# Forward pass of a three-layer transformer with several kinds of attention

A Trainium2 kernel in Tile, and a series of changes to it. Each change is traced through the code, then its result is given.

The kernel is a list of `Step` objects that `run` emits one after another, with `pump` streaming weights ahead of them. Each weight unit goes by DMA into one of seven `w_raw` buffers and, unless it is marked raw, is converted into a high and a low `F32R` part in `w_hi` and `w_lo` (three buffers each), and `mm3` multiplies with three matmuls. PSUM is split into three tags of whole banks: `b` with three slots, `acc` with four and `gv` with one. In the last layer the attention stages are queued in `slots`, and the steps of `slots[i]` are emitted right after the projection step `main[i]`. Tile derives the waits between engines from the accesses to each tile, and a tile holds its slot until its last reader is done.

## The inputs

The reference program's inputs, by name, type and shape:

~~~text
x: float32 [1, 256, 1024]
c: float32 [1, 1024]
mod_w: float32 [2, 1024, 6144]
mod_b: float32 [2, 6144]
norm_mix: float32 [2, 1024]
norm_ffn: float32 [2, 1024]
ffn_w_in: float32 [2, 1024, 5632]
ffn_w_out: float32 [2, 2816, 1024]
a_w_in: float32 [1, 1024, 4096]
a_w_out: float32 [1, 1024, 1024]
a_lb: float32 [1, 1024]
a_out_norm: float32 [1, 128]
kv_norm: float32 [1024]
kv_mod_w: float32 [1024, 2048]
kv_mod_b: float32 [2048]
kv_w: float32 [1024, 2048]
b_w_q: float32 [1, 1024, 1024]
b_w_o: float32 [1, 1024, 1024]
b_rel_bias: float32 [1, 320, 16]
final_norm: float32 [1024]
attn_pre_norm_2: float32 [1, 1024]
attn_post_norm_2: float32 [1, 1024]
ffn_pre_norm_2: float32 [1, 1024]
ffn_post_norm_2: float32 [1, 1024]
w_in_2: float32 [1, 1024, 2700]
w_out_2: float32 [1, 1024, 1024]
nsa_cmp_pos_k_2: float32 [1, 32, 64]
nsa_cmp_w1_k_2: float32 [1, 32, 64, 128]
nsa_cmp_b1_k_2: float32 [1, 128]
nsa_cmp_w2_k_2: float32 [1, 128, 64]
nsa_cmp_pos_v_2: float32 [1, 32, 64]
nsa_cmp_w1_v_2: float32 [1, 32, 64, 128]
nsa_cmp_b1_v_2: float32 [1, 128]
nsa_cmp_w2_v_2: float32 [1, 128, 64]
diff_lambda_q1_2: float32 [1, 32]
diff_lambda_k1_2: float32 [1, 32]
diff_lambda_q2_2: float32 [1, 32]
diff_lambda_k2_2: float32 [1, 32]
diff_subln_2: float32 [1, 64]
swa_sinks_2: float32 [1, 4]
ffn_w_gate_2: float32 [1, 1024, 4096]
ffn_w_up_2: float32 [1, 1024, 4096]
ffn_conv_w_2: float32 [1, 3, 4096]
ffn_conv_b_2: float32 [1, 4096]
ffn_w_down_2: float32 [1, 4096, 1024]
~~~

## The kernel

This version passes the check below. Parts that the changes do not touch are left out, as marked.

~~~python
import math
from contextlib import ExitStack
import numpy as np
import concourse.bass as bass
import concourse.tile as tile
from concourse import mybir
from concourse._compat import with_exitstack
F32 = mybir.dt.float32
F32R = mybir.dt.float32r
I32 = mybir.dt.int32
AF = mybir.ActivationFunctionType
OP = mybir.AluOpType
AX = mybir.AxisListType
P = 128
D = 1024
KT = 8
S = 256
FFN = 2816
DFF = 4096
EPS = 1e-6
MASKED = -1e30
LEVELS = (64, 32, 16, 8, 4, 2, 1)
NF = 5
NG = 6
RAW_BUFS = 7
WT_BUFS = 3
AHEAD = 2
UNIT = 1088
DEV = None
def _tables():
    s = np.arange(P)[:, None]
    t = np.arange(P)[None, :]
    ident = np.eye(P, dtype=np.float32)
    mean_d = np.full((P, P), 1.0 / D, np.float32)
    mean_h = np.full((P, P), 1.0 / P, np.float32)
    mean_64 = np.where(s // 64 == t // 64, 1.0 / 64, 0.0).astype(np.float32)
    def level(h):
        r = (t // (2 * h)) * 2 * h + h - 1
        up = t > r
        return np.where(up, (s > r) & (s <= t), (s > t) & (s <= r)).astype(np.float32)
    lv = {h: level(h) for h in LEVELS}
    suf = (s > t).astype(np.float32)
    pre = (s <= t).astype(np.float32)
    span = [suf, lv[64], lv[32], lv[16], lv[8], lv[4], lv[2], lv[1], pre, lv[64], lv[32], lv[16]]
    span = np.concatenate(span, 1)
    si, ti = s % 32, t[:, :32]
    pair = []
    for h in LEVELS[2:]:
        pair.append((si // (2 * h) == ti // (2 * h)) & (si % (2 * h) < h) & (ti % (2 * h) >= h))
    pair.append(si == ti)
    pair = np.concatenate(pair, 1).astype(np.int32)
    q = np.arange(P)[:, None]
    k = np.arange(S)[None, :]
    dist0 = q - k[:, :P]
    dist1 = q + P - k
    dist = np.concatenate([dist0, dist1], 1).astype(np.float32)
    causal = np.where(dist >= 0, dist, -MASKED).astype(np.float32)
    window = np.where((dist >= 0) & (dist < 128), dist, -MASKED).astype(np.float32)
    slopes = _slopes(1)
    end = np.arange(15) * 16 + 31
    tok = np.arange(2)[None, :, None] * P + np.arange(P)[:, None, None]
    ok = (end[None, None, :] <= tok)
    cb = np.zeros((P, 2, 2, 2, 15), np.float32)
    for e in range(2):
        for p in range(2):
            b = (-slopes[2 * p + e] * (tok - end).astype(np.float32)).astype(np.float32)
            cb[:, e, p] = np.where(ok, b, MASKED)
    early = np.concatenate([ident, mean_d], 1)
    late = np.concatenate([mean_h, mean_64, causal, window, cb.reshape(P, -1),
                           ok.astype(np.float32).reshape(P, -1), ident[::-1], np.tile(np.eye(32, dtype=np.float32)[:, :15], (4, 1))], 1)
    return early, span, pair, late
def _slopes(mixer):
    sl = np.power(np.float32(2.0), np.arange(1, 17, dtype=np.float32) * np.float32(-8.0 / 16))
    return sl[mixer::4].astype(np.float32)
class Unit:
    def __init__(self, k, w, pieces, raw=False):
        self.k, self.w, self.pieces, self.raw_only = k, w, pieces, raw
        self.raw = self.hi = self.lo = None
class Step:
    def __init__(self, fn, units=(), cost=1.0):
        self.fn, self.units, self.cost, self.before = fn, list(units), cost, None
def weave(main, side, start=0.0, end=1.0):
    if not side:
        return list(main)
    total = sum(s.cost for s in main)
    side_total = sum(s.cost for s in side)
    out, done, j, sdone = [], 0.0, 0, 0.0
    for m in main:
        while j < len(side) and done >= total * (start + (end - start) * sdone / side_total):
            out.append(side[j])
            sdone += side[j].cost
            j += 1
        out.append(m)
        done += m.cost
    out.extend(side[j:])
    return out
@with_exitstack
def kernel_body(ctx: ExitStack, tc: tile.TileContext, x, c, mod_w, mod_b, norm_mix, norm_ffn,
                      ffn_w_in, ffn_w_out, a_w_in, a_w_out, a_lb, a_out_norm, kv_norm, kv_mod_w,
                      kv_mod_b, kv_w, b_w_q, b_w_o, b_rel_bias, final_norm, attn_pre_norm_2,
                      attn_post_norm_2, ffn_pre_norm_2, ffn_post_norm_2, w_in_2, w_out_2,
                      nsa_cmp_pos_k_2, nsa_cmp_w1_k_2, nsa_cmp_b1_k_2, nsa_cmp_w2_k_2,
                      nsa_cmp_pos_v_2, nsa_cmp_w1_v_2, nsa_cmp_b1_v_2, nsa_cmp_w2_v_2,
                      diff_lambda_q1_2, diff_lambda_k1_2, diff_lambda_q2_2, diff_lambda_k2_2,
                      diff_subln_2, swa_sinks_2, ffn_w_gate_2, ffn_w_up_2, ffn_conv_w_2,
                      ffn_conv_b_2, ffn_w_down_2, t_early, t_span, t_pair, t_late, out):
    nc = tc.nc
    PE, DV, SC, GP, SY = nc.tensor, nc.vector, nc.scalar, nc.gpsimd, nc.sync
    PE, DV, SC, GP, SY = [DEV.wrap(e) if DEV else e for e in (PE, DV, SC, GP, SY)]
    cst = ctx.enter_context(tc.tile_pool(name="cst", bufs=1))
    big = ctx.enter_context(tc.tile_pool(name="big", bufs=1))
    wts = ctx.enter_context(tc.tile_pool(name="wts", bufs=1))
    wk = ctx.enter_context(tc.tile_pool(name="wk", bufs=2))
    phase = {}
    ps = ctx.enter_context(tc.tile_pool(name="ps", bufs=1, space=bass.MemoryType.PSUM))
    ctx.enter_context(tc.manual_schedule())
    def slot(i, dt=F32, w=2048):
        return big.tile([P, w], dt, name=f"s{i}", tag=f"s{i}", bufs=1)
    def bank(tag="b", bufs=3):
        return ps.tile([P, 512], F32, name="pb_" + tag, tag=tag, bufs=bufs)
    def acc_bank():
        return bank("acc", 4)
    def open_phase(name):
        if "cm" in phase:
            phase["cm"].__exit__(None, None, None)
        phase["cm"] = tc.tile_pool(name=name, bufs=2, reuse_waits="tile")
        phase["p"] = phase["cm"].__enter__()
    def ph(w, name, bufs=2, dt=F32, tag=None):
        return phase["p"].tile([P, w], dt, name=name, tag=tag or name, bufs=bufs)
    def small(w, name, bufs=2, dt=F32):
        return wk.tile([P, w], dt, name=name, tag=name, bufs=bufs)
    def exp_tables():
        SC.preload_act_table_set("natural_log_exp_and_others")
    units = []
    state = {"pos": 0, "dma": 0, "conv": 0, "conv_w": 0, "used_w": 0, "look": -1}
    consumed = []
    def emit_dma(u):
        u.raw = wts.tile([P, UNIT], F32, name="w_raw", tag="w_raw", bufs=RAW_BUFS)[:, :u.k * u.w]
        u.raw = u.raw.rearrange("p (k w) -> p k w", k=u.k)
        for c0, w, ap, *pr in u.pieces:
            p0, p1 = pr or (0, P)
            SY.dma_start(u.raw[p0:p1, :, c0:c0 + w], ap)
    def emit_conv(u):
        n = u.k * u.w
        hi = wts.tile([P, UNIT], F32R, name="w_hi", tag="w_hi", bufs=WT_BUFS)[:, :n]
        lo = wts.tile([P, UNIT], F32R, name="w_lo", tag="w_lo", bufs=WT_BUFS)[:, :n]
# ... lines 147 to 151 left out
    def pump():
        while True:
            moved = False
            i = state["dma"]
            if i < len(units) and (i < RAW_BUFS or consumed[i - RAW_BUFS]):
                emit_dma(units[i])
                state["dma"] += 1
                moved = True
            j = state["conv"]
            if j < state["dma"]:
                u = units[j]
                if u.raw_only:
                    state["conv"] += 1
                    moved = True
                elif state["conv_w"] <= state["used_w"] + AHEAD and j <= state["pos"] + state["look"]:
                    emit_conv(u)
                    consumed[j] = True
                    state["conv"] += 1
                    state["conv_w"] += 1
                    moved = True
            if not moved:
                return
    def run(steps):
        for st in steps:
            units.extend(st.units)
        consumed.extend([False] * len(units))
        pos = 0
        for st in steps:
            pump()
            for u in st.units:
                assert units[pos] is u and state["conv"] > pos
                pos += 1
            state["pos"] = pos
            DEV and DEV.step(st)
            if st.before:
                st.before()
            st.fn(*st.units)
            for i, u in enumerate(st.units):
                if u.raw_only:
                    consumed[pos - len(st.units) + i] = True
                else:
                    state["used_w"] += 1
    def unit_A(w, r0, c0, k=4, width=256):
        ap = w[r0:r0 + k * P, c0:c0 + width].rearrange("(k p) m -> p k m", p=P)
        return Unit(k, width, [(0, width, ap)])
    def unit_row(w, r0):
        ap = w[r0:r0 + P, :].rearrange("(k p) m -> p k m", p=P)
        return Unit(1, D, [(0, D, ap)])
    def unit_gemv(w, r0, c0):
        ap = w[r0:r0 + P, c0:c0 + D].rearrange("(k p) m -> p k m", p=P)
        return Unit(1, D, [(0, D, ap)], raw=True)
    def mm3(o, whi, wlo, xhi, xlo, start, stop):
        PE.matmul(o, lhsT=whi, rhs=xhi, start=start, stop=False, skip_group_check=True)
        PE.matmul(o, lhsT=whi, rhs=xlo, start=False, stop=False, skip_group_check=True)
        PE.matmul(o, lhsT=wlo, rhs=xhi, start=False, stop=stop, skip_group_check=True)
    def lin_A(w, c0, act, evac, alloc=bank):
        box = {}
        def half(i, u):
# ... lines 210 to 213 left out
            for k in range(4):
                for m in range(2):
                    mm3(p[:, 256 * m:256 * m + 256], u.hi[:, k, P * m:P * m + P], u.lo[:, k, P * m:P * m + P],
                        xhi[:, 4 * i + k], xlo[:, 4 * i + k], i == 0 and k == 0 and m == 0, i == 1 and k == 3)
            if i == 1:
                evac(p)
        return [Step(lambda u: half(0, u), [unit_A(w, 0, c0)], 2.6),
                Step(lambda u: half(1, u), [unit_A(w, 512, c0)], 2.6)]
    def lin_B(w, c0, act, evac):
        box = {}
        def quarter(i, u):
# ... lines 225 to 227 left out
            for b in range(2):
                for k in range(2):
                    mm3(box["p"][b], xhi[:, 2 * i + k, P * b:P * b + P], xlo[:, 2 * i + k, P * b:P * b + P],
                        u.hi[:, k], u.lo[:, k], i == 0 and k == 0, i == 3 and k == 1)
            if i == 3:
                evac(box["p"])
        return [Step(lambda u, i=i: quarter(i, u), [unit_A(w, 256 * i, c0, 2, 512)], 2.6) for i in range(4)]
    def acc_pairs(acc, u, k_hi, k_lo, js, start, stop):
        for j in js:
            for m in (2 * j, 2 * j + 1):
                mm3(acc[j][:, 256 * (m % 2):256 * (m % 2) + 256], u.hi[:, 0, P * m:P * m + P],
                    u.lo[:, 0, P * m:P * m + P], k_hi, k_lo, start and m % 2 == 0, stop)
    def out_proj(w, ks, operand, evac, nlast=2):
        box = {}
        def first(i, u):
            if i == 0:
                box["a"] = [acc_bank() for _ in range(4)]
            hi, lo = operand(ks[i])
            acc_pairs(box["a"], u, hi, lo, range(4), i == 0, False)
# ... lines 247 to 256 left out
    early = cst.tile([P, 256], F32, name="early")
    ident, mean_d = early[:, 0:128], early[:, 128:256]
    crow = cst.tile([KT, P], F32, name="crow")
    va = cst.tile([P, P], F32, name="va")
    vb = cst.tile([P, P], F32, name="vb")
    vc = cst.tile([P, P], F32, name="vc")
    va_t = cst.tile([P, P], F32, name="va_t")
    vb_t = cst.tile([P, P], F32, name="vb_t")
    vc_t = cst.tile([P, P], F32, name="vc_t")
    modT = [cst.tile([P, 48], F32, name="mod0"), cst.tile([P, 48], F32, name="mod1")]
    kvmodT = cst.tile([P, 16], F32, name="kvmod")
    crep = cst.tile([P, KT, 32], F32, name="crep")
    ca = cst.tile([P, KT], F32, name="ca")
    ones = cst.tile([P, 32], F32, name="ones")
    x_ss = cst.tile([P, 6], F32, name="x_ss")
    epsc = cst.tile([P, 1], F32, name="epsc")
    cols = cst.tile([P, 80], F32, name="cols")
    w2c = cst.tile([P, 192], F32, name="w2c")
    pos_r = cst.tile([32, P], F32, name="pos_r")
    pos_t = cst.tile([P, 32], F32, name="pos_t")
    lam_v = cst.tile([P, 128], F32, name="lam_v")
    lam_s = cst.tile([P, 4], F32, name="lam_s")
    sinks_b = cst.tile([P, 4], F32, name="sinks_b")
    sinks_8 = cst.tile([P, 4], F32, name="sinks_8")
# ... lines 281 to 302 left out
    vb_rows = off
    def vcol(n):
        o, r, _ = VB[n]
        return vb_t[:, o:o + r]
# ... lines 307 to 309 left out
    hbox = {}
    def hT():
        return hbox["h"]
    x_tok = [slot(5 + i)[:, :D] for i in range(2)]
    def load_early():
        SY.dma_start(crow, rows(c))
        SY.dma_start(early, t_early)
        for b in range(2):
            SC.dma_start(x_tok[b], x[0, P * b:P * b + P, :])
        SC.dma_start(va[0:96], rows(mod_b))
        SC.dma_start(va[96:112], rows(norm_mix))
        SC.dma_start(va[112:128], rows(norm_ffn))
        DV.memset(epsc, EPS)
        DV.memset(ones, 1.0)
# ... lines 324 to 342 left out
    def square(src, w=512):
        sq = small(512, "sq", 3)
        SC.activation(sq[:, :w], src, AF.Square)
        return sq
# ... lines 347 to 372 left out
    def stat_mm(st, sq, j, n=4):
        for m in range(2):
            PE.matmul(st[:, 0:256], lhsT=mean_d, rhs=sq[:, 256 * m:256 * m + 256], start=j == 0 and m == 0,
                      stop=j == n - 1 and m == 1)
    def rstd_of(st, w=256, name="rstd", bufs=2):
        r = small(512, name, bufs)[:, :w]
        SC.activation(r, st, AF.Ln, bias=epsc, scale=1.0)
        SC.activation(r, r, AF.Exp, scale=-0.5)
        return r
    def vec_prep():
        p = bank()
        PE.transpose(p[:, 0:P], va, ident)
        DV.tensor_copy(va_t, p[:, 0:P])
    def vec_prep2():
# ... lines 387 to 401 left out
        DV.tensor_scalar(neg_lam, neg_lam, -lam0, None, op0=OP.add)
    def gemv_fin(s, dst, bias):
        p = bank()
        for i in range(2):
            PE.transpose(p[:, P * i:P * i + P], s[:, P * i:P * i + P], ident)
        src = p[:, 0:256].rearrange("p (i j r) -> p j i r", i=2, j=4)[:, :, :, 0]
        DV.tensor_add(dst.rearrange("p (j i) -> p j i", j=4), src, bias.rearrange("p (j i) -> p j i", j=4))
    def gemv(w, c0, dst, bias):
        box = {}
        def acc(k, u):
# ... lines 412 to 421 left out
        return st + [Step(lambda: gemv_fin(box["s"], dst, bias), [], 0.5)]
    def gemv_v(w, c0, dst, bias):
        box = {}
        def acc(k, u):
# ... lines 426 to 441 left out
    def gemv_mod(layer, i, gemv=gemv):
        return gemv(mod_w[layer], D * i, modT[layer][:, 8 * i:8 * i + 8], modb[layer][:, 8 * i:8 * i + 8])
    def mod(layer, i):
        return modT[layer][:, 8 * i:8 * i + 8]
    def a_col(dst, gain, sc):
        DV.scalar_tensor_tensor(dst, sc, 1.0, gain, op0=OP.add, op1=OP.mult)
    ubox = {}
    def apply(*args):
        for _ in apply_parts(*args):
            pass
    def apply_parts(tag, slots, A, B, rstd, lag=0, k0=0, k1=KT):
        if k0 == 0:
            hi = slot(slots[0], F32R).rearrange("p (k t) -> p k t", k=KT)
# ... lines 455 to 477 left out
    def act(tag):
        return lambda: ubox[tag]
    def stat_lag(j, stats):
        for i in ((), (), (0,), (1, 2), (3,))[j]:
            for st in stats:
                stat_mm(st["p"], st[i], i)
    def barrier(stat, then, fill):
        def f():
            stat_lag(4, [stat])
            stat["r"] = rstd_of(stat["p"][:, 0:256])
            then()
        return fill[:2] + [Step(f)] + fill[2:]
    def late_fin(groups, lag=2):
# ... lines 491 to 498 left out
        return out + ends
    def residual(gate, stat, tables=False):
        def evac(j, p):
            for m in range(2):
# ... lines 503 to 515 left out
    def start_c():
        c_prep()
# ... lines 518 to 542 left out
        def unit(n):
            ap = mod_w[0][256 * n:256 * n + 256, D * i + 512 * h:D * i + 512 * h + 512]
            return Unit(2, 512, [(0, 512, ap.rearrange("(k p) m -> p k m", p=P))], raw=True)
# ... lines 546 to 559 left out
    LATE = 3 * P + 2 * 384 + 120 + 30 + 15
    late = cst.tile([P, LATE], F32, name="late")
# ... lines 562 to 587 left out
    T = {}
# ... lines 589 to 599 left out
        def ev_q(p, j=j):
            SC.activation(T["q"][:, 2 * j:2 * j + 2].rearrange("p k t -> p (k t)"), p, AF.Silu)
        qg.append(lin_A(wa, 256 * j, act("u0"), ev_q, acc_bank))
    for j in range(4):
        def ev_g(p, j=j):
            SC.activation(T["sg"][:, 2 * j:2 * j + 2].rearrange("p k t -> p (k t)"), p, AF.Silu)
# ... lines 606 to 626 left out
        def ev_v(pp, j=j):
            for b in range(2):
                SC.copy(T["v"][b][:, 512 * j:512 * j + 512], pp[b])
        v_steps += lin_B(wa, 2048 + 512 * j, act("u0"), ev_v)
    LF, X, AB, A1, CB, OP_ = {}, {}, {}, {}, {}, {}
    def hg_load():
        exp_tables()
        DV.tensor_copy(tab["m"], tab["raw"])
# ... lines 635 to 740 left out
    def hg_n(p):
# ... lines 742 to 753 left out
        DV.tensor_sub(lo, o, hi.bitcast(F32))
    def S_(f, *a, cost=1.0):
        return Step(lambda: f(*a), [], cost)
    hg = [S_(hg_load), S_(hg_lf, 0), v_steps[0], S_(hg_lf, 1), v_steps[1], S_(hg_t, 0), v_steps[2],
# ... lines 758 to 788 left out
    def apply_ffn(tag, slots, layer, stat, off_col):
        def f():
            if layer == 0:
                open_phase("mid")
            A = cols[:, off_col:off_col + 8]
# ... lines 794 to 796 left out
    def ffn(w_gate, c_gate, w_up, c_up, w_out, rounds, u, gated, hidden, down, down_last, mid=None):
        HB = {}
        gu = []
        for r in range(rounds):
            def ev_gate(p, r=r):
                HB[r] = gated(r, p)
            def ev_up(p, r=r):
                HB[r] = hidden(HB[r], p)
            gate, up = lin_A(w_gate, c_gate + 256 * r, u, ev_gate), lin_A(w_up, c_up + 256 * r, u, ev_up)
            if mid:
                up[0].before = lambda r=r: mid(HB[r])
            gu.append(gate + up)
        box = {}
        def dn(r, i, un):
            if r == 0 and i == 0:
                box["a"] = [acc_bank() for _ in range(4)]
            hi, lo = HB[r]
            down(box["a"], un, hi[:, i], lo[:, i], r == 0 and i == 0)
        def dn_last(ua, ub):
            down_last(box["a"], (ua, ub), HB[rounds - 1])
        st = list(gu[0])
        for r in range(1, rounds):
            st += gu[r]
            for i in range(2):
                st.append(Step(lambda un, r=r, i=i: dn(r - 1, i, un), [unit_row(w_out, 256 * (r - 1) + P * i)], 2.6))
        st.append(Step(dn_last, [unit_row(w_out, 256 * (rounds - 1) + P * i) for i in range(2)], 5.2))
        return st
    def split_hidden(hid):
        hi = ph(512, "hhi", 2, F32R)
        lo = ph(512, "hlo", 2, F32R)
# ... lines 827 to 829 left out
    def swi_gate(r, g):
        sg = small(512, "sig", 2)
        SC.activation(sg, g, AF.Silu)
        return sg
    def mul_hidden(z, u):
        DV.tensor_mul(z, z, u)
        return split_hidden(z)
    def down_T(acc, un, hi, lo, start):
        acc_pairs(acc, un, hi, lo, range(4), start, False)
    def down_T_last(evac):
        def f(acc, us, h):
            for j in range(4):
                for i in range(2):
                    acc_pairs(acc, us[i], h[0][:, i], h[1][:, i], [j], False, i == 1)
                evac(j, acc[j])
        return f
    stB, stC, stD = {}, {}, {}
    A_ = {}
# ... lines 848 to 850 left out
    def unit_bias(i):
        rb = b_rel_bias[0]
        n = P if i < 3 else 64
        src = bass.AP(tensor=rb.tensor, offset=rb.offset + (1 + 64 * i) * 16, ap=[[16, n], [D, 1], [1, D]])
        return Unit(1, D, [(0, D, src, 0, n)], raw=True)
# ... lines 856 to 881 left out
    def u1_part(i):
        if i == 0:
            A_["u1"] = apply_parts("u1", (3, 4), cols[:, 48:56], mod(1, 0), stB["r"], 1)
        next(A_["u1"], None)
# ... lines 886 to 888 left out
        def ev_v1(pp, j=j):
            for b in range(2):
                SC.copy(A_["v"][b][:, 512 * j:512 * j + 512], pp[b])
# ... lines 892 to 896 left out
        def ev_k(p, j=j):
            A_["k", j] = ph(512, "lk", 2)
            SC.copy(A_["k", j], p)
        def ev_q1(p, j=j):
            A_["q", j] = ph(512, "lq", 2)
            SC.activation(A_["q", j], p, AF.Copy, scale=0.125)
# ... lines 903 to 910 left out
    def add_max(t, mx, i, bs, b0, b1, init=-3e38):
        for blk, (cs, bias) in enumerate(((slice(0, P), b0), (slice(P, 384), b1))):
            DV.tensor_tensor_reduce(t[:, i, cs], bs[i][:, cs], bias, op0=OP.add, op1=OP.max, scale=1.0, scalar=init,
                                    accum_out=mx[:, 2 * blk + i:2 * blk + i + 1])
    def softmax_max(mx, scale, sinks=None):
        DV.tensor_scalar(mx, mx, -scale, None, op0=OP.mult)
        se = None
# ... lines 918 to 921 left out
        return mx, se
    def softmax_exp(t, mxse, scale):
        mx, se = mxse
        sm = small(4, "sm", 4)
# ... lines 926 to 953 left out
    def pv(o, pt, v0, v1, start, stop):
        PE.matmul(o, lhsT=v0, rhs=pt[:, 0:S], start=start, stop=False, skip_group_check=True)
        PE.matmul(o[:, P:S], lhsT=v1, rhs=pt[:, S:384], start=False, stop=stop, skip_group_check=True)
    def split_pair(o, hi, lo):
        SC.copy(hi, o)
        DV.tensor_sub(lo, o, hi.bitcast(F32))
# ... lines 960 to 969 left out
    def l1_exp(p):
        t, mx = A_["t", p]
        A_["t", p] = t, softmax_exp(t, mx, 1.0)
    def l1_fin(p):
        t, s = A_["t", p]
        scale_rows(t, softmax_inv(s))
        A_["t", p] = t
    def l1_tr(p):
        A_["pt", p] = [transpose_p(A_["t", p], e, DV.tensor_copy if e else None) for e in range(2)]
# ... lines 979 to 1007 left out
    B_ = {}
    DQ_SCALE = float(np.float32(32 ** -0.5))
    SL = [_slopes(i) for i in range(4)]
    stE, stF = {}, {}
    def final_residual(j, p):
# ... lines 1013 to 1034 left out
        stat_lag(j, [stD, stE])
    def b2_start():
        s3, s4, s5 = slot(3), slot(4), slot(5)
        for i, n in enumerate(("mq", "mk", "nq", "dq")):
# ... lines 1039 to 1048 left out
        B_["lo"] = slot(7, F32R).rearrange("p (k t) -> p k t", k=KT)
    def b2_scale():
        stat_lag(4, [stD, stE])
        open_phase("b2")
# ... lines 1053 to 1058 left out
        B_["r1"], B_["r2"] = r1, r2
    def b2_cols():
        p = bank()
        for b in range(2):
# ... lines 1063 to 1065 left out
    def b2_res(j):
        for k in (2 * j, 2 * j + 1):
            DV.scalar_tensor_tensor(hT()[:, k], hT()[:, k], vcol("final_norm")[:, k:k + 1], B_["r1"], op0=OP.mult,
                                    op1=OP.mult)
# ... lines 1070 to 1115 left out
    def scaled(dst, src):
        n = src.shape[-1] // S
        DV.tensor_mul(dst.rearrange("p (m t) -> p m t", m=n), src.rearrange("p (m t) -> p m t", m=n),
                      B_["r2"][:, None, :].to_broadcast([P, n, S]))
    def ev_pair(name):
        def f(p):
            scaled(B_[name].rearrange("p m t -> p (m t)"), p[0])
        return f
    def ev_v2(name):
        def f(p):
            for b in range(2):
                SC.activation(B_[name][:, b], p[b], AF.Identity, scale=B_["r2c"][:, b:b + 1])
        return f
    def ev_u5(p):
        scaled(B_["ncc"], p[0][:, 0:256])
        scaled(B_["nks"], p[0][:, 256:512])
        scaled(B_["nkw"], p[1][:, 0:256])
    def ev_sk(p):
        scaled(B_["sk0"], p[0][:, 0:256])
        scaled(B_["sk1"], p[0][:, 256:512])
# ... lines 1136 to 1153 left out
    p_sk = lin_At([(2444, 64), (2444, 64), (2508, 64), (2508, 64)], ev_sk)
    def alibi(key, table, slopes, scale):
        B_["ab", key] = []
        for i in range(2):
            bt = ph(384, "alibi", 4)
            GP.tensor_scalar(bt, table, float(-slopes[i] / np.float32(scale)), 1.0, op0=OP.mult, op1=OP.mult)
            B_["ab", key].append(bt)
    def add_alibi(bs, key, scale, sinks=None, sinks8=None):
        t = ph(768, "att", 4).rearrange("p (i c) -> p i c", i=2)
        mx = small(4, "mx", 4)
# ... lines 1164 to 1167 left out
    def head_rows(q_, e, n=64):
        return q_[n * e:n * e + n]
    def tr2(key):
        B_["pt", key] = [transpose_p(B_["t", key], e, DV.tensor_copy if e else None) for e in range(2)]
    def finish_pair(o, k):
        split_pair(o, B_["hi"][:, k], B_["lo"][:, k])
    def m_sc(p):
        bs = at_scores([head_rows(B_["mq"][:, p], e) for e in range(2)],
                       [head_rows(B_["mk"][:, p], e) for e in range(2)], bank if p else acc_bank)
        B_["t", ("m", p)] = add_alibi(bs, ("m", p), 0.125)
    def m_ex(p):
        t, mx = B_["t", ("m", p)]
        B_["t", ("m", p)] = t, softmax_exp(t, mx, 0.125)
    def ms_fin(kind, p):
        t, s = B_["t", (kind, p)]
        scale_rows(t, softmax_inv(s))
        B_["t", (kind, p)] = t
# ... lines 1185 to 1191 left out
    def d_sc(p):
        bs = at_scores([head_rows(B_["dq"][:, p], i, 32) for i in range(4)],
                       [head_rows(B_["dk"][:, p], i, 32) for i in range(4)])
        B_["t", ("d", p)] = add_alibi([bs[0], bs[2]], ("d", p), DQ_SCALE) + \
            add_alibi([bs[1], bs[3]], ("d", p), DQ_SCALE)
    def d_ex(p):
        ta, ma, tb, mb = B_["t", ("d", p)]
        B_["t", ("d", p)] = ta, tb, softmax_exp(ta, ma, DQ_SCALE), mb
    def d_ex2(p):
        ta, tb, sa, mb = B_["t", ("d", p)]
        B_["t", ("d", p)] = ta, tb, sa, softmax_exp(tb, mb, DQ_SCALE)
    def d_fin(p):
# ... lines 1204 to 1207 left out
        B_["t", ("d", p)] = ta, tb, rb
    def d_mix(p):
        ta, tb, rb = B_["t", ("d", p)]
        for b in range(2):
            for i in range(2):
                cs = slice(0, P) if b == 0 else slice(P, 384)
                DV.scalar_tensor_tensor(ta[:, i, cs], tb[:, i, cs], rb[:, 2 * b + i:2 * b + i + 1], ta[:, i, cs],
                                        op0=OP.mult, op1=OP.add)
        B_["t", ("d", p)] = ta
    def d_pv(p):
# ... lines 1218 to 1223 left out
        B_["dsq", p] = square(o[:, 0:S], S)
    def d_norm(p):
        st = bank()
        PE.matmul(st[:, 0:S], lhsT=mean_64, rhs=B_["dsq", p][:, 0:S], start=True, stop=True)
        r = rstd_of(st[:, 0:S])
        t = small(512, "sig", 2)[:, 0:S]
        DV.scalar_tensor_tensor(t, B_["do", p][:, 0:S], cols[:, 72:73], r, op0=OP.mult, op1=OP.mult)
        finish_pair(t, 4 + p)
    def c_x():
        xp = ph(1024, "cx", 1)
        GP.memset(xp, 0.0)
        xp = xp.rearrange("p (l n) -> p l n", l=32)
        B_["xp"] = xp
        xv = B_["ncc"].rearrange("p (n l) -> p l n", l=16)
        for i in range(2):
            DV.tensor_add(xp[:, 16 * i:16 * i + 16, 0:15], xv[:, :, i:i + 15],
                          pos_t[:, 16 * i:16 * i + 16, None].to_broadcast([P, 16, 15]))
        B_["hid"] = [bank("gv", 1), acc_bank()]
    def c_hid(j, u):
        for l in range(8):
            g = l % 4
            for e in range(2):
                PE.matmul(B_["hid"][e][32 * g:32 * g + 32, 0:P], lhsT=B_["xp"][64 * e:64 * e + 64, 8 * j + l, :],
                          rhs=u.raw[64 * e:64 * e + 64, l, :], start=j == 0 and l < 4, stop=j == 3 and l >= 4,
                          tile_position=(64 * e, 32 * g), skip_group_check=True)
    def unit_w1(j):
        u = Unit(8, P, [], raw=True)
        for e, w in ((0, nsa_cmp_w1_k_2), (1, nsa_cmp_w1_v_2)):
            u.pieces.append((0, P, w[0, 8 * j:8 * j + 8].rearrange("l d f -> d l f"), 64 * e, 64 * e + 64))
        return u
    def c_copy():
        for e in range(2):
            g = ph(P, "cg", 2)
            DV.tensor_copy(g, B_["hid"][e][:, 0:P])
            B_["hid"][e] = g
    def c_sum():
        b = bank()
        for e in range(2):
            g = B_["hid"][e]
            PE.matmul(b[:, 16 * e:16 * e + 15], lhsT=g, rhs=pick15, start=True, stop=True)
        B_["hsum"] = b
    def c_act():
        B_["hT"] = ph(32, "chid", 1).rearrange("p (e n) -> p e n", e=2)
        for e, n in enumerate(("b1_k", "b1_v")):
            SC.activation(B_["hT"][:, e, 0:15], B_["hsum"][:, 16 * e:16 * e + 15], AF.Gelu_apprx_tanh, bias=vcol(n))
        exp_tables()
    def c_kv():
        b = bank()
        PE.matmul(b[:, 0:15], lhsT=w2c[:, 0:128], rhs=B_["hT"][:, 0, 0:15], start=True, stop=True)
        PE.matmul(b[0:15, 64:128], lhsT=B_["hT"][:, 1, 0:15], rhs=w2c[:, 128:192], start=True, stop=True)
        B_["kc"] = ph(16, "kc", 1)
        B_["vc"] = ph(64, "vc", 1)
        DV.tensor_copy(B_["kc"][:, 0:15], b[:, 0:15])
        DV.tensor_copy(B_["vc"][0:15], b[0:15, 64:128])
    def c_sc():
        bs = [bank(), bank()]
        for p in range(2):
            for b in range(2):
                for e in range(2):
                    PE.matmul(bs[e][:, 30 * p + 15 * b:30 * p + 15 * b + 15],
                              lhsT=B_["nq"][64 * e:64 * e + 64, p, P * b:P * b + P],
                              rhs=B_["kc"][64 * e:64 * e + 64, 0:15], start=True, stop=True)
        s = ph(120, "csc", 1)
        for e in range(2):
            DV.scalar_tensor_tensor(s[:, 60 * e:60 * e + 60], bs[e][:, 0:60], 0.125, cmp_bias[:, 60 * e:60 * e + 60],
                                    op0=OP.mult, op1=OP.add)
        s8 = s.rearrange("p (g n) -> p g n", g=8)
        m8 = small(8, "m8", 1)
        r8 = small(8, "r8", 1)
        DV.tensor_reduce(m8, s8, axis=AX.X, op=OP.max)
        DV.tensor_sub(s8, s8, m8[:, :, None].to_broadcast([P, 8, 15]))
        SC.activation(s, s, AF.Exp)
        s4 = s.rearrange("p (g b n) -> p g b n", g=4, b=2)
        ok = cmp_ok.rearrange("p (b n) -> p b n", b=2)[:, None].to_broadcast([P, 4, 2, 15])
        DV.tensor_mul(s4, s4, ok)
        DV.tensor_reduce(r8, s8, axis=AX.X, op=OP.add)
        DV.tensor_scalar(r8, r8, 1e-30, None, op0=OP.max)
        DV.reciprocal(r8, r8)
        r4 = r8.rearrange("p (e q b) -> p e q b", e=2, q=2)
        for e in range(2):
# ... lines 1304 to 1306 left out
        B_["cp"] = s8
    def c_tr():
        B_["cpt"] = ph(1024, "cpt", 1)
        for e in range(2):
# ... lines 1311 to 1313 left out
            SC.copy(B_["cpt"][0:15, 512 * e:512 * e + 512], b[0:15])
    def n_sc(it):
        p, j = it
        k_ = B_["nks" if j == 1 else "nkw"]
        bs = at_scores([head_rows(B_["nq"][:, p], e) for e in range(2)], [head_rows(k_, e) for e in range(2)])
        B_["t", ("n", it)] = add_alibi(bs, ("n", p), 0.125)
    def n_ex(it):
        p, j = it
        t, mx = B_["t", ("n", it)]
        B_["t", ("n", it)] = t, softmax_exp(t, mx, 0.125)
    def n_fin(it):
        p, j = it
        t, s = B_["t", ("n", it)]
# ... lines 1327 to 1330 left out
        B_["t", ("n", it)] = t
    def n_pv(it):
        p, j = it
        if j == 2:
# ... lines 1335 to 1337 left out
        for e in range(2):
            pv(o[64 * e:64 * e + 64, 0:S], B_["pt", ("n", it)][e], B_["v6"][:, 0, c0:c0 + 64],
               B_["v6"][:, 1, c0:c0 + 64], j == 2, False)
    def n_end(p):
        o = B_["no", p]
        for e in range(2):
# ... lines 1344 to 1347 left out
    def s_sc(p):
        k_ = B_["sk0" if p == 0 else "sk1"]
        bs = at_scores([head_rows(B_["sq"][:, p], e) for e in range(2)], [head_rows(k_, e) for e in range(2)])
        B_["t", ("s", p)] = add_alibi(bs, ("s", p), 0.125, sinks_b[:, 2 * p:2 * p + 2], sinks_8[:, 2 * p:2 * p + 2])
    def s_ex(p):
        t, mx = B_["t", ("s", p)]
        B_["t", ("s", p)] = t, softmax_exp(t, mx, 0.125)
    def s_pv(p):
# ... lines 1356 to 1360 left out
        finish_pair(o[:, 0:S], 6 + p)
    def ab_step(it):
        kind, p = it
        if kind == "n":
            p, j = p
            if j == 1:
                return
        n = {"m": 0, "n": 1, "d": 2, "s": 3}[kind]
        alibi((kind, p), window if kind == "s" else causal, SL[n][2 * p:2 * p + 2],
              DQ_SCALE if kind == "d" else 0.125)
    def f2_evac(j, p):
        B_["y", j] = p
# ... lines 1373 to 1376 left out
        stat_lag(j, [stF])
    proj = out_proj(w_out_2[0], [2, 3, 4, 5, 6, 7, 0, 1], lambda k: (B_["hi"][:, k], B_["lo"][:, k]), f2_evac, 1)
    def f2_start():
        stat_lag(4, [stF])
        r = rstd_of(stF["p"][:, 0:256])
        hi = slot(1, F32R).rearrange("p (k t) -> p k t", k=KT)
        lo = slot(2, F32R).rearrange("p (k t) -> p k t", k=KT)
        ubox["f2"] = (hi, lo)
        pre = vcol("ffn_pre")
        for k in range(KT + 2):
            if k < KT:
                t = small(256, "nt", 3)
                DV.scalar_tensor_tensor(t, B_["y", k // 2][:, 256 * (k % 2):256 * (k % 2) + 256],
                                        vcol("attn_post")[:, k:k + 1], r, op0=OP.mult, op1=OP.mult)
                GP.tensor_add(hT()[:, k], hT()[:, k], t)
                SC.activation(hi[:, k], hT()[:, k], AF.Identity, scale=pre[:, k:k + 1])
            if k > 1:
                DV.scalar_tensor_tensor(lo[:, k - 2], hT()[:, k - 2], pre[:, k - 2:k - 1],
                                        hi[:, k - 2].bitcast(F32), op0=OP.mult, op1=OP.subtract)
        for j in range(4):
            stF[j] = ph(768, "att", 4)[:, 0:512]
            SC.activation(stF[j], hT()[:, 2 * j:2 * j + 2].rearrange("p k t -> p (k t)"), AF.Square)
    def f2_scale():
        st = bank()
        for j in range(4):
            stat_mm(st, stF[j], j)
        B_["rs"] = rstd_of(st[:, 0:256])
    def rs_pair():
        return B_["rs"][:, None, :].to_broadcast([P, 2, S])
    def conv_gate(r, g):
        a = ph(768, "att", 4)[:, 0:512]
        DV.tensor_mul(a.rearrange("p (m t) -> p m t", m=2), g.rearrange("p (m t) -> p m t", m=2), rs_pair())
        z = small(512, "sig", 2)
        for m in range(2):
            f = 2 * r + m
            am, zm = a[:, 256 * m:256 * m + 256], z[:, 256 * m:256 * m + 256]
            SC.activation(zm, am, AF.Identity, bias=vcol("conv_b")[:, f:f + 1], scale=vc_t[:, 64 + f:65 + f])
            DV.scalar_tensor_tensor(zm[:, 1:256], am[:, 0:255], vc_t[:, 32 + f:33 + f], zm[:, 1:256], op0=OP.mult,
                                    op1=OP.add)
            DV.scalar_tensor_tensor(zm[:, 2:256], am[:, 0:254], vc_t[:, f:f + 1], zm[:, 2:256], op0=OP.mult,
                                    op1=OP.add)
        return z
    def conv_gelu(z):
        SC.activation(z, z, AF.Gelu_apprx_tanh)
        zp = z.rearrange("p (m t) -> p m t", m=2)
        GP.tensor_mul(zp, zp, rs_pair())
    def down_B(acc, un, hi, lo, start, tbs=(0, 1), stop=False):
        for b in tbs:
            for i in range(2):
                mm3(acc[2 * b + i], hi[:, P * b:P * b + P], lo[:, P * b:P * b + P],
                    un.hi[:, 0, 512 * i:512 * i + 512], un.lo[:, 0, 512 * i:512 * i + 512], start, stop)
    def down_B_last(acc, us, h):
        exp_tables()
        for b in range(2):
            for f in range(2):
                down_B(acc, us[f], h[0][:, f], h[1][:, f], False, (b,), f == 1)
            ss = small(2, "ss", 2)
            for i in range(2):
                sq = small(512, "sq", 3)
                SC.activation(sq, acc[2 * b + i], AF.Square, accum_out=ss[:, i:i + 1])
            m = small(1, "ms", 2)
            DV.tensor_add(m, ss[:, 0:1], ss[:, 1:2])
            SC.activation(m, m, AF.Ln, bias=epsc, scale=1.0 / D)
            SC.activation(m, m, AF.Exp, scale=-0.5)
            for i in range(2):
                o = ph(512, "ot", 4)
                DV.scalar_tensor_tensor(o, acc[2 * b + i], m, B_["grow"][:, 512 * i:512 * i + 512], op0=OP.mult,
                                        op1=OP.mult)
                DV.tensor_add(o, o, B_["xtok"][b][:, 512 * i:512 * i + 512])
                SY.dma_start(out[0, P * b:P * b + P, 512 * i:512 * i + 512], o)
    def x_tok_step(b, j):
        if j == 0:
            B_.setdefault("xtok", []).append(slot(3 + b)[:, 0:D])
        p = bank("gv", 1)
        for i in range(4):
            PE.transpose(p[:, P * i:P * i + P], hT()[:, 4 * j + i, P * b:P * b + P], ident)
        SC.copy(B_["xtok"][b][:, 512 * j:512 * j + 512], p)
    def grow_load():
        B_["grow"] = ph(D, "grow", 1)
        GP.dma_start(B_["grow"], bass.AP(tensor=ffn_post_norm_2.tensor, offset=ffn_post_norm_2.offset,
                                         ap=[[0, P], [1, D]]))
    items = [("n", (0, 2)), ("n", (0, 1)), ("n", (1, 2)), ("n", (1, 1)), ("d", 0), ("d", 1), ("s", 0), ("s", 1),
             ("m", 0), ("m", 1)]
    f_sc = {"m": m_sc, "d": d_sc, "n": n_sc, "s": s_sc}
    f_ex = {"m": m_ex, "d": d_ex, "n": n_ex, "s": s_ex}
    f_fin = {"m": lambda p: ms_fin("m", p), "d": d_fin, "n": n_fin, "s": lambda p: ms_fin("s", p)}
    f_pv = {"m": m_pv, "d": d_pv, "n": n_pv, "s": s_pv}
    main = p_u6 + p_dq + p_dk + p_dv + p_sq + p_sk + p_mq + p_mk + p_mv + proj[:7]
    slots = [[] for _ in range(len(main))]
    def put(i, f, *a, front=False):
        slots[i].insert(0 if front else len(slots[i]), S_(f, *a))
    for i, (kind, p) in enumerate(items):
        h = 2 * i
        if kind == "n" and p[1] == 2:
            put(h + 5, f_pv[kind], p)
            put(h + 7, f_pv[kind], (p[0], 1))
            put(h + 8, n_end, p[0], front=True)
        elif kind != "n":
            put(h + 6 - (kind == "s" and p) * 1 if kind != "m" else h + 4, f_pv[kind], p)
        if kind == "d":
            put(h + 2, d_ex2, p)
            put(h + 4, d_mix, p, front=True)
            put(h + 7, d_norm, p)
        put(h + (5 if kind == "d" else 4 if (kind, p) == ("s", 0) or kind == "n" else 3), tr2, (kind, p))
        put(h, f_sc[kind], p)
        if i < 9:
            put(h, ab_step, items[i + 1])
        put(h + 1, f_ex[kind], p)
        put(h + (3 if kind == "d" else 2), f_fin[kind], p, front=True)
    hid = [Step(lambda u, j=j: c_hid(j, u), [unit_w1(j)], 0.6) for j in range(4)]
    slots[0].insert(0, hid[2])
    slots[1][:0] = [hid[3], S_(c_copy)]
    for i, f in ((2, c_sum), (3, c_act), (4, c_kv), (5, c_sc), (7, c_tr)):
        put(i, f, front=True)
    steps += [Step(b2_start)] + p_u5[:1] + [Step(b2_scale)] + p_u5[1:2] + [Step(b2_cols)] + p_u5[2:] + [S_(c_x)]
    steps += [S_(ab_step, items[0])] + p_nq[:1] + hid[:1] + p_nq[1:] + hid[1:2]
    res = [S_(b2_res, j) for j in range(4)]
    for i, (m, sl) in enumerate(zip(main, slots)):
        steps += [m] + sl + (res[i - 16:i - 15] if 16 <= i < 20 else [])
    steps += proj[7:]
    steps.append(Step(f2_start))
    f2 = ffn(ffn_w_gate_2[0], 0, ffn_w_up_2[0], 0, ffn_w_down_2[0], 16, act("f2"), conv_gate, mul_hidden, down_B, down_B_last, conv_gelu)
    f2.insert(1, Step(f2_scale))
    steps += weave(f2, [S_(grow_load)] + [S_(x_tok_step, b, j) for b in range(2) for j in range(2)], 0.1, 0.7)
    load_early()
    run(steps)
    phase["cm"].__exit__(None, None, None)
_INS = ["x", "c", "mod_w", "mod_b", "norm_mix", "norm_ffn", "ffn_w_in", "ffn_w_out", "a_w_in", "a_w_out",
        "a_lb", "a_out_norm", "kv_norm", "kv_mod_w", "kv_mod_b", "kv_w", "b_w_q", "b_w_o", "b_rel_bias",
        "final_norm", "attn_pre_norm_2", "attn_post_norm_2", "ffn_pre_norm_2", "ffn_post_norm_2", "w_in_2",
        "w_out_2", "nsa_cmp_pos_k_2", "nsa_cmp_w1_k_2", "nsa_cmp_b1_k_2", "nsa_cmp_w2_k_2",
        "nsa_cmp_pos_v_2", "nsa_cmp_w1_v_2", "nsa_cmp_b1_v_2", "nsa_cmp_w2_v_2", "diff_lambda_q1_2",
        "diff_lambda_k1_2", "diff_lambda_q2_2", "diff_lambda_k2_2", "diff_subln_2", "swa_sinks_2",
        "ffn_w_gate_2", "ffn_w_up_2", "ffn_conv_w_2", "ffn_conv_b_2", "ffn_w_down_2"]
def kernel(**inputs):
    import concourse.bacc as _bacc
    from concourse.bass_utils import run_bass_kernel_spmd
    nc = _bacc.Bacc("TRN2", target_bir_lowering=False, num_devices=1)
    arrays, aps = {}, []
    host = [(n, np.ascontiguousarray(inputs[n])) for n in _INS]
    host += list(zip(("t_early", "t_span", "t_pair", "t_late"), _tables()))
    for n, a in host:
        name = f"in_{n}_dram"
        arrays[name] = np.ascontiguousarray(a)
        aps.append(nc.dram_tensor(name, a.shape, mybir.dt.from_np(a.dtype), kind="ExternalInput").ap())
    out = nc.dram_tensor("out_0_dram", (1, S, D), F32, kind="ExternalOutput").ap()
# ... lines 1523 to 1527 left out
~~~

## The check

Each version is built for the chip and then run in the instruction-level simulator with its race detector on. The run must end, and the outputs must be finite and agree with the reference within bounds. A version can fail by a data race (a PSUM bank conflict among them), a semaphore race, a deadlock, NaN or inf, wrong values, a read of memory that it has not written, or a refusal by the build. The simulator fills memory that was never written with NaN and refuses most reads of bytes that still belong to an earlier tile. Tile gives a tile its slot at its first write; tiles of one tag take their slots in the order in which the code first writes them, while other ready work may be reordered; a deadlock over slots is found when the kernel is built.

## Change 1, to the kernel above

~~~diff
--- before.py
+++ after.py
@@ -182,7 +182,6 @@
                 assert units[pos] is u and state["conv"] > pos
                 pos += 1
             state["pos"] = pos
-            DEV and DEV.step(st)
             if st.before:
                 st.before()
             st.fn(*st.units)
@@ -1263,10 +1262,21 @@
             PE.matmul(b[:, 16 * e:16 * e + 15], lhsT=g, rhs=pick15, start=True, stop=True)
         B_["hsum"] = b
     def c_act():
-        B_["hT"] = ph(32, "chid", 1).rearrange("p (e n) -> p e n", e=2)
+        h = ph(32, "chid", 1).rearrange("p (e n) -> p e n", e=2)[:, :, 0:15]
+        z = ph(32, "chz", 1).rearrange("p (e n) -> p e n", e=2)[:, :, 0:15]
         for e, n in enumerate(("b1_k", "b1_v")):
-            SC.activation(B_["hT"][:, e, 0:15], B_["hsum"][:, 16 * e:16 * e + 15], AF.Gelu_apprx_tanh, bias=vcol(n))
-        exp_tables()
+            DV.tensor_scalar(h[:, e], B_["hsum"][:, 16 * e:16 * e + 15], vcol(n), None, op0=OP.add)
+        DV.tensor_mul(z, h, h)
+        DV.tensor_scalar(z, z, 0.044715, 1.0, op0=OP.mult, op1=OP.add)
+        DV.tensor_mul(z, z, h)
+        DV.tensor_scalar(z, z, -2.0 * math.sqrt(2.0 / math.pi), 80.0, op0=OP.mult, op1=OP.min)
+        SC.activation(z, z, AF.Exp)
+        B_["hT"], B_["hz"] = h, z
+    def c_act2():
+        h, z = B_["hT"], B_["hz"]
+        DV.tensor_scalar(z, z, 1.0, None, op0=OP.add)
+        DV.reciprocal(z, z)
+        DV.tensor_mul(h, h, z)
     def c_kv():
         b = bank()
         PE.matmul(b[:, 0:15], lhsT=w2c[:, 0:128], rhs=B_["hT"][:, 0, 0:15], start=True, stop=True)
@@ -1486,8 +1496,8 @@
     hid = [Step(lambda u, j=j: c_hid(j, u), [unit_w1(j)], 0.6) for j in range(4)]
     slots[0].insert(0, hid[2])
     slots[1][:0] = [hid[3], S_(c_copy)]
-    for i, f in ((2, c_sum), (3, c_act), (4, c_kv), (5, c_sc), (7, c_tr)):
-        put(i, f, front=True)
+    for i, f in ((2, c_sum), (2, c_act), (3, c_act2), (4, c_kv), (5, c_sc), (7, c_tr)):
+        put(i, f, front=f != c_act)
     steps += [Step(b2_start)] + p_u5[:1] + [Step(b2_scale)] + p_u5[1:2] + [Step(b2_cols)] + p_u5[2:] + [S_(c_x)]
     steps += [S_(ab_step, items[0])] + p_nq[:1] + hid[:1] + p_nq[1:] + hid[1:2]
     res = [S_(b2_res, j) for j in range(4)]
~~~

The change replaces the `Gelu_apprx_tanh` activation in `c_act` with vector arithmetic and an `Exp`, adds a finishing step `c_act2`, reschedules both, and removes the `DEV.step` line. Two things are to be checked: whether the `B_["hsum"]` bank stays intact, without blocking tag `b`, until the later `c_act` reads it, and whether `B_["hT"]` equals the tanh GELU when `c_kv` reads it.

`c_sum` heads slot 2 and takes one `bank()` of tag `b`, which has three slots. Its two matmuls write columns 0–14 and 16–30 with `start=True`. The second clears the bank's has_written bits, but by the Trainium skill's PSUM page the data stay, so both sums stand. `c_act` closes slot 2, behind `n_fin`, `n_sc` and `ab_step`; the kernel above reads the bank one `main` step later, so the hold only gets shorter. Its two `DV.tensor_scalar` reads need `c_sum` and a column of `vb_t`, no later bank, so the slot comes free.

Tanh GELU equals h / (1 + exp(-2·sqrt(2/π)·h·(1 + 0.044715·h²))). `c_act` builds that exponent in `z`, caps it at 80, where exp is 5.5e34 and finite, and applies `Exp`. `c_act2` adds 1, inverts and multiplies into `h`. A capped element comes out below 2e-35·|h|, which is zero in effect. `c_act2` heads slot 3 and `c_kv` slot 4, and every read column of the 0:15 views is written. With `DEV = None` the removed line emitted nothing.

Verdict: it passes the check.

Result: the version passed the check.

## Change 2, on top of change 1

~~~diff
--- before.py
+++ after.py
@@ -182,6 +182,7 @@
                 assert units[pos] is u and state["conv"] > pos
                 pos += 1
             state["pos"] = pos
+            DEV and DEV.step(st)
             if st.before:
                 st.before()
             st.fn(*st.units)
@@ -1496,8 +1497,8 @@
     hid = [Step(lambda u, j=j: c_hid(j, u), [unit_w1(j)], 0.6) for j in range(4)]
     slots[0].insert(0, hid[2])
     slots[1][:0] = [hid[3], S_(c_copy)]
-    for i, f in ((2, c_sum), (2, c_act), (3, c_act2), (4, c_kv), (5, c_sc), (7, c_tr)):
-        put(i, f, front=f != c_act)
+    for i, f in ((2, c_sum), (3, c_act), (4, c_kv), (5, c_sc), (7, c_tr)):
+        put(i, f, front=True)
     steps += [Step(b2_start)] + p_u5[:1] + [Step(b2_scale)] + p_u5[1:2] + [Step(b2_cols)] + p_u5[2:] + [S_(c_x)]
     steps += [S_(ab_step, items[0])] + p_nq[:1] + hid[:1] + p_nq[1:] + hid[1:2]
     res = [S_(b2_res, j) for j in range(4)]
~~~

The change restores the `DEV.step` line, moves `c_act` to the front of slot 3, and takes `c_act2` out of the list of queued steps. Two things are to be checked: whether the `B_["hsum"]` bank keeps its sums until `c_act` reads it in slot 3, and whether `B_["hT"]` holds the finished GELU when `c_kv` uses it as a matmul operand.

`c_sum` heads slot 2 and writes columns 0–14 and 16–30 of its bank; `c_act` now heads slot 3. Between them stand the rest of slot 2 and `main[3]`. A tile keeps its slot until its last reader, and the two `DV.tensor_scalar` reads in `c_act` are those readers, so no `b` tile taken in between can land in this bank. The reads need only `c_sum` and a bias column. The sums arrive intact.

`c_act` writes `h` once, as sum plus bias, and ends with `Exp` on `z` and `B_["hT"], B_["hz"] = h, z`. The three instructions that turn `h` into the GELU, `z + 1`, the reciprocal and `DV.tensor_mul(h, h, z)`, are in `c_act2`. No entry of the queue names `c_act2` and nothing calls it.

So `c_kv` in slot 4 multiplies by the bare pre-activation. At h = -3 the GELU is about -0.0036, and `c_kv` gets -3. All bytes it reads were written and the `Exp` result in `z` goes unread, so nothing stops the run; `kc` and `vc` carry the error through the compressed branch into the output.

Verdict: it gives wrong values.

Result: the version gave wrong values.

~~~text
output 0 (1, 256, 1024): relative error 1.779e-01 (under 2e-2 is asked for); farthest at (0, 160, 791): 95.6059799194336 for 38.947059631347656
~~~

## Change 3, on top of change 1

~~~diff
--- before.py
+++ after.py
@@ -106,7 +106,6 @@
                       ffn_conv_b_2, ffn_w_down_2, t_early, t_span, t_pair, t_late, out):
     nc = tc.nc
     PE, DV, SC, GP, SY = nc.tensor, nc.vector, nc.scalar, nc.gpsimd, nc.sync
-    PE, DV, SC, GP, SY = [DEV.wrap(e) if DEV else e for e in (PE, DV, SC, GP, SY)]
     cst = ctx.enter_context(tc.tile_pool(name="cst", bufs=1))
     big = ctx.enter_context(tc.tile_pool(name="big", bufs=1))
     wts = ctx.enter_context(tc.tile_pool(name="wts", bufs=1))
@@ -1414,6 +1413,8 @@
     def rs_pair():
         return B_["rs"][:, None, :].to_broadcast([P, 2, S])
     def conv_gate(r, g):
+        if r == 0:
+            f2_scale()
         a = ph(768, "att", 4)[:, 0:512]
         DV.tensor_mul(a.rearrange("p (m t) -> p m t", m=2), g.rearrange("p (m t) -> p m t", m=2), rs_pair())
         z = small(512, "sig", 2)
@@ -1496,8 +1497,8 @@
     hid = [Step(lambda u, j=j: c_hid(j, u), [unit_w1(j)], 0.6) for j in range(4)]
     slots[0].insert(0, hid[2])
     slots[1][:0] = [hid[3], S_(c_copy)]
-    for i, f in ((2, c_sum), (2, c_act), (3, c_act2), (4, c_kv), (5, c_sc), (7, c_tr)):
-        put(i, f, front=f != c_act)
+    for i, f in ((2, c_sum), (2, c_act), (3, c_act2), (4, c_kv), (6, c_sc), (7, c_tr)):
+        put(i, f, front=f not in (c_act, c_kv, c_tr))
     steps += [Step(b2_start)] + p_u5[:1] + [Step(b2_scale)] + p_u5[1:2] + [Step(b2_cols)] + p_u5[2:] + [S_(c_x)]
     steps += [S_(ab_step, items[0])] + p_nq[:1] + hid[:1] + p_nq[1:] + hid[1:2]
     res = [S_(b2_res, j) for j in range(4)]
@@ -1506,7 +1507,6 @@
     steps += proj[7:]
     steps.append(Step(f2_start))
     f2 = ffn(ffn_w_gate_2[0], 0, ffn_w_up_2[0], 0, ffn_w_down_2[0], 16, act("f2"), conv_gate, mul_hidden, down_B, down_B_last, conv_gelu)
-    f2.insert(1, Step(f2_scale))
     steps += weave(f2, [S_(grow_load)] + [S_(x_tok_step, b, j) for b in range(2) for j in range(2)], 0.1, 0.7)
     load_early()
     run(steps)
~~~

The change drops the `DEV.wrap` line, calls `f2_scale` from the first `conv_gate`, and moves `c_kv`, `c_sc` and `c_tr` to later positions. Two things are to be checked: whether `f2_scale` reads the four `stF` tiles before tag `att` reuses their slots and finds a free `b` bank, and whether `kc`, `vc`, `cp` and `cpt` are each written before their readers are emitted.

`f2_start` fills `stF[0]` to `stF[3]` from `ph(768, "att", 4)`, all four slots. The next `att` tile is `a` in the first `conv_gate`, which runs at the end of the gate's second step and calls `f2_scale` before taking `a`. The woven side steps begin at a tenth of a total cost of 249.6, ten steps in, and use no `att` tile. The eight matmuls of the four `stat_mm` calls therefore read the squares first and release the slots. Of tag `b`'s three slots, `g` holds one and `st` takes a second; the up projection starts in a later step. `rstd_of` sets `B_["rs"]` ahead of the first `rs_pair()`.

`c_act2` heads slot 3, and `c_kv` closes slot 4, writing `kc` and `vc` from the finished `h`. `c_sc` heads slot 6, reads `kc` and sets `cp`; `c_tr` closes slot 7 and writes `cpt`. The matmuls of `n_pv` in slots 5 and 7 read only `pt` and `v6`, and the first `n_end` stands in slot 8. Every writer precedes its reader. `DEV` is `None`, so the dropped line rebound each engine to itself.

Verdict: it passes the check.

Result: the version passed the check.

## Change 4, on top of change 3

~~~diff
--- before.py
+++ after.py
@@ -26,7 +26,6 @@
 WT_BUFS = 3
 AHEAD = 2
 UNIT = 1088
-DEV = None
 def _tables():
     s = np.arange(P)[:, None]
     t = np.arange(P)[None, :]
@@ -1420,17 +1419,15 @@
         z = small(512, "sig", 2)
         for m in range(2):
             f = 2 * r + m
-            am, zm = a[:, 256 * m:256 * m + 256], z[:, 256 * m:256 * m + 256]
-            SC.activation(zm, am, AF.Identity, bias=vcol("conv_b")[:, f:f + 1], scale=vc_t[:, 64 + f:65 + f])
-            DV.scalar_tensor_tensor(zm[:, 1:256], am[:, 0:255], vc_t[:, 32 + f:33 + f], zm[:, 1:256], op0=OP.mult,
+            gm, zm = g[:, 256 * m:256 * m + 256], z[:, 256 * m:256 * m + 256]
+            SC.activation(zm, gm, AF.Identity, bias=vcol("conv_b")[:, f:f + 1], scale=vc_t[:, 64 + f:65 + f])
+            DV.scalar_tensor_tensor(zm[:, 1:256], gm[:, 0:255], vc_t[:, 32 + f:33 + f], zm[:, 1:256], op0=OP.mult,
                                     op1=OP.add)
-            DV.scalar_tensor_tensor(zm[:, 2:256], am[:, 0:254], vc_t[:, f:f + 1], zm[:, 2:256], op0=OP.mult,
+            DV.scalar_tensor_tensor(zm[:, 2:256], gm[:, 0:254], vc_t[:, f:f + 1], zm[:, 2:256], op0=OP.mult,
                                     op1=OP.add)
         return z
     def conv_gelu(z):
         SC.activation(z, z, AF.Gelu_apprx_tanh)
-        zp = z.rearrange("p (m t) -> p m t", m=2)
-        GP.tensor_mul(zp, zp, rs_pair())
     def down_B(acc, un, hi, lo, start, tbs=(0, 1), stop=False):
         for b in tbs:
             for i in range(2):
@@ -1472,38 +1469,36 @@
     f_ex = {"m": m_ex, "d": d_ex, "n": n_ex, "s": s_ex}
     f_fin = {"m": lambda p: ms_fin("m", p), "d": d_fin, "n": n_fin, "s": lambda p: ms_fin("s", p)}
     f_pv = {"m": m_pv, "d": d_pv, "n": n_pv, "s": s_pv}
-    main = p_u6 + p_dq + p_dk + p_dv + p_sq + p_sk + p_mq + p_mk + p_mv + proj[:7]
+    main = p_dq + p_dk + p_dv + p_sq + p_sk + p_mq + p_mk + p_mv + proj[:7]
     slots = [[] for _ in range(len(main))]
-    def put(i, f, *a, front=False):
-        slots[i].insert(0 if front else len(slots[i]), S_(f, *a))
-    for i, (kind, p) in enumerate(items):
-        h = 2 * i
+    for i, it in enumerate(items):
+        kind, p = it
         if kind == "n" and p[1] == 2:
-            put(h + 5, f_pv[kind], p)
-            put(h + 7, f_pv[kind], (p[0], 1))
-            put(h + 8, n_end, p[0], front=True)
+            slots[2 * i + 4].append(S_(f_pv[kind], p))
+            slots[2 * i + 6].append(S_(f_pv[kind], (p[0], 1)))
+            slots[2 * i + 7].append(S_(n_end, p[0]))
         elif kind != "n":
-            put(h + 6 - (kind == "s" and p) * 1 if kind != "m" else h + 4, f_pv[kind], p)
+            slots[2 * i + 4 + (kind in "ds")].append(S_(f_pv[kind], p))
         if kind == "d":
-            put(h + 2, d_ex2, p)
-            put(h + 4, d_mix, p, front=True)
-            put(h + 7, d_norm, p)
-        put(h + (5 if kind == "d" else 4 if (kind, p) == ("s", 0) or kind == "n" else 3), tr2, (kind, p))
-        put(h, f_sc[kind], p)
+            slots[2 * i + 3].append(S_(d_mix, p))
+            slots[2 * i + 7].append(S_(d_norm, p))
+        slots[2 * i + 3 + (kind == "d")].append(S_(tr2, it))
+        slots[2 * i].append(S_(f_sc[kind], p))
         if i < 9:
-            put(h, ab_step, items[i + 1])
-        put(h + 1, f_ex[kind], p)
-        put(h + (3 if kind == "d" else 2), f_fin[kind], p, front=True)
+            slots[2 * i].append(S_(ab_step, items[i + 1]))
+        slots[2 * i + 1].append(S_(f_ex[kind], p))
+        slots[2 * i + 2].insert(0, S_(f_fin[kind], p))
     hid = [Step(lambda u, j=j: c_hid(j, u), [unit_w1(j)], 0.6) for j in range(4)]
-    slots[0].insert(0, hid[2])
-    slots[1][:0] = [hid[3], S_(c_copy)]
-    for i, f in ((2, c_sum), (2, c_act), (3, c_act2), (4, c_kv), (6, c_sc), (7, c_tr)):
-        put(i, f, front=f not in (c_act, c_kv, c_tr))
-    steps += [Step(b2_start)] + p_u5[:1] + [Step(b2_scale)] + p_u5[1:2] + [Step(b2_cols)] + p_u5[2:] + [S_(c_x)]
-    steps += [S_(ab_step, items[0])] + p_nq[:1] + hid[:1] + p_nq[1:] + hid[1:2]
+    slots[0].insert(0, hid[3])
+    slots[0].insert(1, S_(c_copy))
+    for i, f in ((1, c_sum), (2, c_act), (3, c_kv), (5, c_sc), (6, c_tr)):
+        slots[i].insert(0, S_(f))
+    steps += [Step(b2_start)] + p_u5[:1] + [Step(b2_scale)] + p_u5[1:2] + [Step(b2_cols)] + p_u5[2:]
+    steps += p_nq[:1] + [S_(c_x), S_(ab_step, items[0])] + p_nq[1:] + hid[:1] + p_u6[:1] + hid[1:2] + p_u6[1:]
+    steps += hid[2:3]
     res = [S_(b2_res, j) for j in range(4)]
     for i, (m, sl) in enumerate(zip(main, slots)):
-        steps += [m] + sl + (res[i - 16:i - 15] if 16 <= i < 20 else [])
+        steps += [m] + sl + (res[i - 14:i - 13] if 14 <= i < 18 else [])
     steps += proj[7:]
     steps.append(Step(f2_start))
     f2 = ffn(ffn_w_gate_2[0], 0, ffn_w_up_2[0], 0, ffn_w_down_2[0], 16, act("f2"), conv_gate, mul_hidden, down_B, down_B_last, conv_gelu)
~~~

The change deletes `DEV = None`, makes the convolution read `g` directly, drops the multiply by `rs_pair()` from `conv_gelu`, and rewrites the slot schedule. Two things are to be checked: whether the `B_["rs"]` normalization still reaches both the gate and the up product, and whether the new schedule runs every stage that `d_fin` and `c_kv` depend on before they read its results.

`conv_gate` still writes `a`, but nothing reads it: the convolution takes `gm` from raw `g`, and `conv_gelu` stops after the Gelu, so `B_["rs"]` reaches neither product. `d_ex2` and `c_act2` are queued nowhere, so `d_fin` and `c_kv` would get unfinished operands. These faults spoil values; slots are settled earlier, in the build.

`p_u6`, two steps (`res` moves from 16 to 14), leaves `main`, while items stay at `2 * i`. The eight 256-column projections left need two units each, 2048 floats per partition against `UNIT = 1088`, so `proj[0]` becomes `main[16]`. It runs `box["a"] = [acc_bank() for _ in range(4)]` and writes all four: 4 of 4 `acc` slots held.

Slot 16 follows with item 8, `m_sc(0)`, whose `at_scores` is given `acc_bank` and needs two slots; none is free. The four go back only after `f2_start` reads `B_["y", ...]`, once all eight `k` are accumulated. Two of those come from the `m` pairs, the first of which needs exactly these scores. `m_sc(0)` waits for the projection and the projection for `m_sc(0)`.

Verdict: it deadlocks.

Result: the version deadlocked.

~~~text
DeadlockException: Deadlock detected!
Tile pb_acc_10214 (needed by I-10216, InstMatmult from kernel.py::904) is waiting for a slot of tag 'acc' of pool 'ps' (bufs=4); all of that tag's slots are held by pb_acc_10174, pb_acc_10175, pb_acc_10176, pb_acc_10177.
Tile w_hi_10257 (needed by I-10259, InstTensorCopy from kernel.py::146) is waiting for a slot of tag 'w_hi' (without tag= or offset=, a tile's tag is its name) of pool 'wts' (bufs=3); all of that tag's slots are held by w_hi_10060, w_hi_10132, w_hi_10202.
Tile w_raw_10261 (needed by I-10262, InstDMACopy from kernel.py::140) is waiting for a slot of tag 'w_raw' (without tag= or offset=, a tile's tag is its name) of pool 'wts' (bufs=7); all of that tag's slots are held by w_raw_10016, w_raw_10064, w_raw_10136, w_raw_10206, w_raw_9830, w_raw_9902, w_raw_9946.
[cut]
~~~
